# A change to a kernel

A Trainium2 kernel in raw Bass. Each change is traced through the code before it is run; then its result is given, and at the end why.

## The inputs

From the reference program:

~~~python
D_MODEL = 1024
BATCH = 1
SEQ = 256
DEPTH = 2
DEC_BATCH = 8
DEC_SEQ = 4
PAST_LEN = 1024
PAGE_SIZE = 128
N_EVEN = (DEPTH + 1) // 2
N_ODD = DEPTH // 2
HEAD_DIM = 64
N_Q_HEADS = 8
N_KV_HEADS = 2
Q_PER_KV = N_Q_HEADS // N_KV_HEADS
ROT_DIM = HEAD_DIM // 4
ROPE_THETA = 500000.0
N_IDX_HEADS = 4
IDX_DIM = 64
TOPK_MAX = 256
Q_BLOCK = 128
ATTN_DIM = N_Q_HEADS * HEAD_DIM
KV_DIM = N_KV_HEADS * HEAD_DIM
CONV_DIM = D_MODEL // 2
CONV_W = 3
IN_EVEN_SIZES = (ATTN_DIM, KV_DIM, KV_DIM, N_IDX_HEADS * IDX_DIM, IDX_DIM, N_IDX_HEADS, CONV_DIM, CONV_DIM, CONV_DIM)
IN_EVEN_DIM = sum(IN_EVEN_SIZES)
IN_EVEN_SPLITS = tuple(int(c) for c in np.cumsum(IN_EVEN_SIZES)[:-1])
OUT_EVEN_DIM = ATTN_DIM + CONV_DIM
RWKV_HEAD = 64
RWKV_HEADS = D_MODEL // RWKV_HEAD
LORA_W = 64
LORA_A = 64
LORA_G = 128
GN_EPS = 64e-5
D_FF = 2816
N_EXPERTS = 8
TOP_K_EXPERTS = 2
RMS_EPS = 1e-6
kernel_name = 'dsa_shortconv_rwkv7_moe_step'
~~~

The reference program's inputs, by name, type and shape:

~~~text
x_prompt: float32 [1, 256, 1024]
x_sample: float32 [8, 4, 1024]
cache_k: float32 [1, 80, 128, 2, 64]
cache_v: float32 [1, 80, 128, 2, 64]
cache_idx_k: float32 [1, 80, 128, 64]
state_conv: float32 [1, 8, 2, 512]
state_shift: float32 [1, 8, 1024]
state_wkv: float32 [1, 8, 16, 64, 64]
page_table: int32 [8, 8]
norm_mix_even: float32 [1, 1024]
w_in_even: float32 [1, 1024, 2628]
conv_w: float32 [1, 3, 512]
w_out_even: float32 [1, 1024, 1024]
norm_ffn_even: float32 [1, 1024]
ffn_gate: float32 [1, 1024, 2816]
ffn_up: float32 [1, 1024, 2816]
ffn_down: float32 [1, 2816, 1024]
norm_mix_odd: float32 [1, 1024]
rwkv_mu: float32 [1, 6, 1024]
rwkv_w_rkv: float32 [1, 3, 1024, 1024]
rwkv_w0: float32 [1, 1024]
rwkv_w1: float32 [1, 1024, 64]
rwkv_w2: float32 [1, 64, 1024]
rwkv_a0: float32 [1, 1024]
rwkv_a1: float32 [1, 1024, 64]
rwkv_a2: float32 [1, 64, 1024]
rwkv_g1: float32 [1, 1024, 128]
rwkv_g2: float32 [1, 128, 1024]
rwkv_k_k: float32 [1, 1024]
rwkv_k_a: float32 [1, 1024]
rwkv_r_k: float32 [1, 16, 64]
rwkv_ln_w: float32 [1, 1024]
rwkv_ln_b: float32 [1, 1024]
rwkv_w_o: float32 [1, 1024, 1024]
norm_ffn_odd: float32 [1, 1024]
moe_router: float32 [1, 1024, 8]
moe_gate: float32 [1, 8, 1024, 2816]
moe_up: float32 [1, 8, 1024, 2816]
moe_down: float32 [1, 8, 2816, 1024]
norm_final: float32 [1024]
~~~

## The kernel

This version passes the check below. Parts that the changes do not touch are left out, as marked.

~~~python
from contextlib import ExitStack
import numpy as np
import concourse.bass as bass
from concourse import mybir
F32 = mybir.dt.float32
I32 = mybir.dt.int32
U32 = mybir.dt.uint32
ALU = mybir.AluOpType
ACT = mybir.ActivationFunctionType
AX = mybir.AxisListType
P = 128
D = 1024
# ... lines 13 to 16 left out
T = TP + NS
# ... lines 18 to 58 left out
def constants():
    p = np.arange(P)
    c = {}
    c["ident"] = np.eye(P)
# ... lines 63 to 124 left out
NCOL = _at
# ... lines 126 to 165 left out
def build(nc, I, O):
# ... lines 167 to 186 left out
    cst = sbt("cst", [P, NCOL])
    C = {k: cst[:, a:b] for k, (a, b) in COL.items()}
    vecT = sbt("vecT", [P, 2 * P + 64])
    xT = sbt("xT", [P, KC, T])
# ... lines 191 to 193 left out
    bk = [nc.alloc_psum_tensor(f"bk{i}", [P, 512], F32) for i in range(8)]
# ... lines 195 to 292 left out
    rmask = sbt("rmask", [P, T], at=starts["cst"] + 4 * COL["cos"][0])
    rn = sbt("rn", [P, T], at=starts["rs"])
    head_of = sbt("head_of", [P, 2, 2, HD], at=starts["cst"] + 4 * COL["sin"][0])
# ... lines 296 to 355 left out
    w_rt = sbt("w_rt", [P, KC, NE], at=starts["cst"] + 4 * (COL["causal"][1] - KC * NE))
    gain_f = sbt("gain_f", [P, D], at=starts["cst"] + 4 * COL["cos"][0])
# ... lines 358 to 380 left out
    got = sbt("got", [P, 2, D], at=starts["xT"])
# ... lines 382 to 385 left out
    in_slot = sbt("in_slot", [P, 3, NE * CAP], at=starts["xT"])
    assert ends["in_slot"] <= starts["ms"]
    slot_no = sbt("slot_no", [P, P], at=starts["xT"])
# ... lines 389 to 409 left out
    dve_chain, pool_chain = sem("dve_chain"), sem("pool_chain")
# ... lines 411 to 520 left out
    mm = nc.tensor.matmul
# ... lines 522 to 601 left out
    def _(sp):
        HEAD_COLS = COL["ones"][1]
        sp.dma_start(cst[:, 0:HEAD_COLS], I["consts"][:, 0:HEAD_COLS]).then_inc(ident_in, 16)
        for h in range(2):
            sp.dma_start(xT[:, 4 * h:4 * h + 4], I["xT"][:, 4 * h:4 * h + 4]).then_inc(xT_in[h], 16)
# ... lines 607 to 612 left out
        sp.dma_start(cst[:, HEAD_COLS:], I["consts"][:, HEAD_COLS:]).then_inc(cst_in, 16)
# ... lines 614 to 668 left out
    def _(pe):
# ... lines 670 to 692 left out
        def turn_ikeys(bs):
            for b in bs:
# ... lines 695 to 697 left out
                for m in range(TOK // 2):
                    last = nc.tensor.transpose(bk[(0, 5)[b % 2]][:, m * P:(m + 1) * P],
                                               ik_pages[:, b, 2 * m:2 * m + 2].rearrange("p a d -> p (a d)"), C["ident"])
                last.then_inc(ikT_mm, 1)
        def turn_keys(n):
# ... lines 703 to 708 left out
            for m in range(4):
                last = nc.tensor.transpose(bk[(0, 5)[half]][:, m * P:(m + 1) * P], k_pages[:, b, 4 * half + m], C["ident"])
# ... lines 711 to 750 left out
        for i, (t0, tn) in enumerate(TILES):
            last = nc.tensor.transpose(bk[4][0:tn, 8 * i:8 * i + NIH], iwT[:, t0:t0 + tn], C["ident"][0:NIH, 0:NIH])
# ... lines 753 to 804 left out
        for i, (t0, tn) in enumerate(TILES):
            for m, part in enumerate((rp[:, RK], raw[:, 8], rp[:, RIK])):
                last = nc.tensor.transpose(bk[1 + i][0:tn, m * P:(m + 1) * P], part[:, t0:t0 + tn], C["ident"])
# ... lines 808 to 832 left out
        for o in range(2):
            pe.wait_ge(pp_ok, o + 1)
            pe.wait_ge(sp_ok, 2)
            for s in range(o + 1):
                for h in range(NQ):
# ... lines 838 to 840 left out
                    last = nc.tensor.transpose(bk[turned_banks[n // 4 % 4]][:, (n % 4) * P:(n % 4 + 1) * P],
                                               probs[:, o, h, s * P:(s + 1) * P], C["ident"])
# ... lines 843 to 878 left out
        def turn_probs(g):
# ... lines 880 to 883 left out
            for n in range(9):
# ... lines 885 to 887 left out
                last = nc.tensor.transpose(bk[o][0:w_, at:at + P], att_s[:, g, n * P:n * P + w_], C["ident"])
# ... lines 889 to 916 left out
        for c in range(4):
            last = nc.tensor.transpose(bk[4][0:2 + 2 * NB, c * P:(c + 1) * P], u_last[:, c], C["ident"])
        last.then_inc(turn_mm, 1)
        for g in range(2):
            pe.wait_ge(small_dve, done_at[f"o{g}"])
            pe.wait_ge(psT_ok, 2)
            last = nc.tensor.transpose(bk[2][:, P * g:P * g + P], o_rows[:, g], C["ident"])
# ... lines 924 to 933 left out
        for a in range(2):
            last = nc.tensor.transpose(bk[0][:, P * a:P * a + P], os_rows[:, a], C["ident"])
# ... lines 936 to 994 left out
        for c in range(KC):
            last = nc.tensor.transpose(bk[(5, 0)[c // 4]][0:1 + NB, (c % 4) * P:(c % 4 + 1) * P], e_last[:, c], C["ident"])
# ... lines 997 to 1061 left out
        def turn(name, src):
            x, y = bank_of[name]
            for hp in range(KC):
                last = nc.tensor.transpose(bk[(x, y)[hp // 4]][:, (hp % 4) * P:(hp % 4 + 1) * P], src(hp), C["ident"])
# ... lines 1066 to 1068 left out
        def turn_s(src, rows_):
            for hp in range(KC):
                last = nc.tensor.transpose(bk[6 + hp // 4][0:rows_, (hp % 4) * P:(hp % 4 + 1) * P], src[:, hp],
                                           C["ident"][0:P, 0:P])
# ... lines 1073 to 1136 left out
        for i, (name, before) in enumerate((("B0", "A1"), ("B1", "W0"), ("K0", "W1"), ("K1", "B0"))):
# ... lines 1138 to 1271 left out
                    mm(bk[K_BANKS[hp][odd]][half_(par ^ odd), 0:HALF_NB], C["ident64"][r],
                       Ss[r, hp].rearrange("p (j o v) -> p o j v", o=2, v=HD)[:, odd], start=True, stop=False,
                       skip_group_check=True)
            for b in range(NB):
                odd, at = b % 2, b // 2 * HD
                for par in range(2):
                    r = half_(par)
                    last = mm(bk[K_BANKS[hp][odd]][half_(par ^ odd), at:at + HD], BKm[r, hp, b], Zs[r, hp],
                              start=False, stop=True, skip_group_check=True)
            last.then_inc(sm_mm, 1)
        turned(pe, "y0")
        new_state(0)
        turned(pe, "y1")
        new_state(1)
        turned_s(pe, "y")
        new_state(2)
        for hp in range(3, KC):
            turned_s(pe, f"K{hp - 3}")
            new_state(hp)
        def turn_y(c, i):
            t0, tn = TILES[i]
            if i < 2:
                return nc.tensor.transpose(bk[yT_bank(c)][:, t0:t0 + tn], y_rows[:, i, c * P:(c + 1) * P], C["ident"])
            r = slice(NS * (c // 2), NS * (c // 2) + NS)
            return nc.tensor.transpose(bk[yT_bank(c)][:, t0:t0 + tn], y_s[r, P * (c % 2):P * (c % 2) + P], C["ident"][r, r])
        pe.wait_ge(gn_pool, gp_at["n0"])
        pe.wait_ge(gn_dve, gd_at["n2"])
        for c in range(4):
            if c % 2 == 0:
                turned_s(pe, f"K{c // 2 + 5}")
            turn_y(c, 0)
            turn_y(c, 2)
        pe.wait_ge(gn_dve, gd_at["n1"])
        for c in range(KC):
            if c >= 4:
                if c < 6:
                    turned_s(pe, "K7")
                elif c == 6:
                    pe.wait_ge(gn_act, ga_at["z2"])
                else:
                    pe.wait_ge(*oT_at[3])
                turn_y(c, 0)
                turn_y(c, 2)
            turn_y(c, 1).then_inc(yT_mm, 1)
        def projected(c):
            if c == 4:
                pe.wait_ge(tk_ok, 3)
            pe.wait_ge(om_ok, KC + c + 1)
            for i, (t0, tn) in enumerate(TILES):
                last = nc.tensor.transpose(bk[i][0:tn, P * (c % 4):P * (c % 4) + P], xT[:, c, t0:t0 + tn], C["ident"])
                if c % 4 == 3:
                    last.then_inc(tk_mm, 1)
            pe.wait_ge(xn_ok, 2 * KC + 2 + c + 1)
            mm(bk[3][0:NE, 0:T], w_rt[:, c], x_g[:, c % 2], start=c == 0, stop=c == KC - 1).then_inc(lg_mm, 1)
        for c in range(KC):
            if c >= 4:
                pe.wait_ge(om_ok, KC + c - 3)
            pe.wait_ge(slot_in[(n0 + c) % RING], landed[n0 + c])
            w = ro[c][:, :].rearrange("p (k n) -> p k n", k=KC)
            for k in range(KC):
                if c == 0:
                    pe.wait_ge(*oT_at[k])
                last = mm(bk[OUT_BANK(c)][:, 0:T], w[:, k], gT[:, k], start=k == 0, stop=k == KC - 1)
            last.then_inc(om_mm, 1)
            if c == 1:
                pe.wait_ge(s_ok, 4)
                turned(pe, "c3")
                for hp in range(KC):
                    last = nc.tensor.transpose(bk[bank_of["c3"][hp // 4]][0:HD, (hp % 4) * P:(hp % 4 + 1) * P],
                                               Sp[:, 1, hp], C["ident"])
                last.then_inc(turn_mm, 1)
            if c == 2:
                pe.wait_ge(turn_ok, 4)
                pe.wait_ge(rt_in, 32)
                projected(0)
            if c >= 2:
                projected(c - 1)
        projected(KC - 1)
        n0 += KC
        pe.wait_ge(gn_dve, gd_at["lgT"])
# ... lines 1352 to 1357 stand in the diff
            for j in range(i + 1):
                jn = TILES[j][1]
                last = mm(bk[0][0:tn, NE * i:NE * i + NE], C["before" if j == i else "ones"][0:jn, 0:tn], sel[0:jn, j],
                          start=j == 0, stop=j == i)
        for j in range(3):
# ... lines 1363 to 1368 stand in the diff
                in_parts = xr[:, i].rearrange("p (k q d) -> p q k d", k=KC, q=4)
                for g in range(3):
                    for q in range(4):
                        last = mm(gate_bk[g // 2][32 * q:32 * q + 32, 256 * (g % 2):256 * (g % 2) + 256],
                                  pick[:, i, 32 * g:32 * g + 32], in_parts[:, q],
                                  start=i == 0 and g != 1, stop=i == 2, skip_group_check=True)
            last.then_inc(xe_mm, 1)
        def token_of_slot(blk):
            pe.wait_ge(in_slot_ok, blk + (IDX_OK + 1))
            for i in range(3):
                slots = in_slot[:, i].rearrange("p (e g s) -> p g e s", g=3, s=32)
                for g in range(3):
                    last = mm(down_bk[0][32 * g:32 * g + 32, 0:NE * 32], token_no[:, i], slots[:, g], start=i == 0, stop=i == 2)
            last.then_inc(row_mm, 1)
        def scatter(blk, g):
            i, half = SCATTER[g]
            if g == 0:
                pe.wait_ge(gt_ok, blk + 1)
                pe.wait_ge(ye_ok, blk * (2 * NE) + 2 * NE)
            if g == 1:
                pe.wait_ge(scaled_mix_then_ye, blk * (2 * NE) + MIXED + 2 * NE)
            if g >= 3:
                pe.wait_ge(sc_ok, blk * 6 + 6 + g - 2)
            t0, tn = TILES[i]
            for q in range(tn // 32):
                at = 32 * (q + half * (i == 2))
                last = mm(up_bk[g % 3][at:at + 32, :], giveT[:, t0 + 32 * q:t0 + 32 * q + 32],
                          ye[:, 512 * half:512 * half + 512], start=True, stop=True)
            last.then_inc(sc_mm, 1)
        def piece(blk, e, ph, i):
            landed_, base, step = piece_in(PART_OF[ph], i)
            pe.wait_ge(landed_, blk * (2 * NE * step) + (base + step * (2 * e + ph // 3 + 1)))
        def widen(blk, e, ph, banks, done, before_k):
            for k in range(KC):
                before_k(k)
                piece(blk, e, ph, k)
                for g in range(3):
                    for c in range(4):
                        last = mm(banks[g][32 * c:32 * c + 32, 0:FQ], xe[:, k, 32 * g:32 * g + 32],
                                  parts[PART_OF[ph]][:, FH * k + FQ * c:FH * k + FQ * c + FQ],
                                  start=k == 0, stop=k == KC - 1)
                    if k == KC - 1:
                        last.then_inc(done, 1)
                if k < KC - 1:
                    last.then_inc(piece_use, 1)
        def narrow(blk, e, ph, half):
            for m in range(NM):
                for i in range((D * m) // FH + (m > 0), (D * m + D - 1) // FH + 1):
                    piece(blk, e, ph, i)
                for g in range(3):
                    if m == 0:
                        pe.wait_ge(hid_ok, blk * (6 * NE) + FC + 6 * e + 3 * half + g + 1)
                    for q in range(4):
                        last = mm(down_bk[g // 2][32 * q:32 * q + 32, 256 * (g % 2):256 * (g % 2) + 256],
                                  hidT[:, half, g, 32 * m:32 * m + 32],
                                  parts[PART_OF[ph]][:, D * m + 256 * q:D * m + 256 * q + 256],
                                  start=half == 0 and m == 0 and g != 1, stop=half == 1 and m == NM - 1,
                                  skip_group_check=True)
                if m < NM - 1:
                    last.then_inc(piece_use, 1)
            last.then_inc(down_mm, 1)
        def expert(blk, e):
            def gate0_k(k):
                if k == 0:
                    pe.wait_ge(xe_ok, blk * (2 * NE) + 2 * e + 2)
                    pe.wait_ge(silu_ok, blk * (6 * NE) + FC + 6 * e)
            def up0_k(k):
                if k == 0 and e == 0:
                    pe.wait_ge(sc_ok, blk * 6 + 6)
            def gate1_k(k):
                if k == 0:
                    pe.wait_ge(silu_ok, blk * (6 * NE) + FC + 6 * e + 3)
            def up1_k(k):
                if k == 0:
                    pe.wait_ge(hid_ok, blk * (6 * NE) + FC + 6 * e + 3)
            widen(blk, e, 0, gate_bk, gu_mm, gate0_k)
            widen(blk, e, 1, up_bk, up_mm, up0_k)
            if e == 0:
                token_of_slot(blk)
            widen(blk, e, 2, gate_bk, gu_mm, gate1_k)
            widen(blk, e, 3, up_bk, up_mm, up1_k)
            if e:
                pe.wait_ge(ye_ok, blk * (2 * NE) + 2 * e)
                pe.wait_ge(scaled_mix_then_ye, blk * (2 * NE) + MIXED + 2 * e)
            else:
                pe.wait_ge(row_ok, blk * 3 + (SEL_OK + 1))
            narrow(blk, e, 4, 0)
            if e == LAST:
                pe.wait_ge(silu_ok, blk * (6 * NE) + FC + 6 * e + 6)
                pe.wait_ge(pick_ok, blk + 2)
                for i, (t0, tn) in enumerate(TILES):
                    last = nc.tensor.transpose(gate_bk[2][0:CAP, t0:t0 + tn], give[0:tn, i], C["ident"][0:tn, 0:tn])
                last.then_inc(gt_mm, 1)
            narrow(blk, e, 5, 1)
        pe.wait_ge(blocks_ok, 1)
        n_blocks = pe.value_load(blocks[0:1, 0:1], min_val=1, max_val=T // CAP)
# ... lines 1465 to 1470 stand in the diff
            for g in range(6):
                scatter(blk, g)
    @block.scalar
    def _(act):
        act.wait_ge(small_dve, done_at["ones"])
        nc.scalar.copy(rstd[:], ss[:])
        act.dma_start(pg_rep[:], I["pages"]).then_inc(ids_in, 16)
        act.dma_start(vecT[:], I["vectors"]).then_inc(vec_in, 16)
        for c in range(KC):
            act.wait_ge(xT_in[c // 4], 16)
            nc.scalar.activation(sq0[:, c], xT[:, c], ACT.Square).then_inc(ss_ok, 1)
        def in_raw(j):
            act.wait_ge(job_mm, j + 1)
            if j == 0:
                nc.scalar.copy(raw[0:HD, 0], bk[1][0:HD, 0:T])
                nc.scalar.copy(raw[HD:P, 0], bk[1][0:HD, 0:T])
                nc.scalar.copy(iwT[:], bk[1][HD:HD + NIH, 0:T]).then_inc(job_ok, 1)
            else:
                nc.scalar.copy(raw[:, j], bk[1 + j % 3][:, 0:T]).then_inc(job_ok, 1)
        def ikeys(bs):
            for b in bs:
                act.wait_ge(ikT_mm, b + 1)
                nc.scalar.copy(ikeysT[:, b], bk[(0, 5)[b % 2]][:]).then_inc(ikT_ok, 1)
        def conv_in(j):
            act.wait_ge(job_mm, j + 1)
            m = j - N_ATT
            nc.scalar.copy(ccb[:, m % 3, m // 3], bk[1 + j % 3][:, 0:T]).then_inc(job_ok, 1)
        def exps(i):
            n = P * (i + 1)
            act.wait_ge(shift_ok, i + 1)
            for h in range(NQ):
                nc.scalar.activation(probs[:, i, h, 0:n], probs[:, i, h, 0:n], ACT.Exp, bias=mxp[:, i, h:h + 1],
                                     accum_out=smp[:, i, h:h + 1]).then_inc(expp_ok, 1)
        def shares(i):
            n = P * (i + 1)
            act.wait_ge(small_dve, done_at[f"sum{i}"])
            for h in range(NQ):
                last = nc.scalar.activation(probs[:, i, h, 0:n], probs[:, i, h, 0:n], ACT.Copy, scale=smp[:, i, h:h + 1])
            last.then_inc(pp_ok, 1)
        in_raw(0)
        act.wait_ge(small_dve, done_at["ms0"])
        nc.scalar.activation(rs[:], ms[:], ACT.Sqrt)
        nc.scalar.activation(rstd[:], ss[:], ACT.Sqrt).then_inc(sq0_ok, 1)
        in_raw(1)
        in_raw(2)
        ikeys(range(0, 8))
        act.wait_ge(small_mm, small_at["iw"])
        act.wait_ge(small_dve, done_at["rs2"])
        for i, (t0, tn) in enumerate(TILES):
            last = nc.scalar.activation(iw[0:tn, i, :], bk[4][0:tn, 8 * i:8 * i + NIH], ACT.Copy, scale=rstd16[0:tn, i:i + 1])
        last.then_inc(iw_ok, 1)
        for j in range(3, N_ATT):
            in_raw(j)
        for n in range(2 * NB):
            act.wait_ge(kT_mm, n + 1)
            nc.scalar.copy(keysT[:, n // 2, 512 * (n % 2):512 * (n % 2) + 512], bk[(0, 5)[n % 2]][:]).then_inc(kT_ok, 1)
        act.wait_ge(turn_mm, 1)
        for i, (t0, tn) in enumerate(TILES):
            nc.scalar.copy(rows[0:tn, i, 0], bk[1 + i][0:tn, 0:P])
            nc.scalar.activation(rows[0:tn, i, 1], bk[1 + i][0:tn, P:2 * P], ACT.Copy, scale=rstd[0:tn, i:i + 1])
            last = nc.scalar.copy(rows[0:tn, i, 2], bk[1 + i][0:tn, 2 * P:3 * P])
        last.then_inc(turn_ok, 1)
        for g in range(2):
            act.wait_ge(qk_mm, g + 1)
            for half in range(2):
                last = nc.scalar.copy(att_s[:, g, 512 * half:512 * half + 512], bk[((6, 7), (0, 5))[g][half]][:])
            last.then_inc(qk_ok, 1)
        act.wait_ge(qk_mm, 3)
        nc.scalar.copy(att_s[:, :, PAST:NK], bk[4][:, 96:96 + 2 * TS].rearrange("p (g t) -> p g t", g=2)).then_inc(qk_ok, 1)
        act.wait_ge(turn_ok, 1)
        act.dma_start(O["v_sample"][0].rearrange("b t g d -> (b t) (g d)"), rows[0:NS, 2, 1, 0:P]).then_inc(temp_out, 16)
        for name, m, w_ in (("k", 0, P), ("v", 1, P), ("idx_k", 2, HD)):
            flat_p = O[name + "_prompt"][0, 0].rearrange("(i p) g d -> p i (g d)", p=P) if m < 2 \
                else O[name + "_prompt"][0, 0].rearrange("(i p) d -> p i d", p=P)
            flat_s = O[name + "_sample"][0].rearrange("b t g d -> (b t) (g d)") if m < 2 \
                else O[name + "_sample"][0].rearrange("b t d -> (b t) d")
            act.dma_start(flat_p, rows[:, 0:2, m, 0:w_]).then_inc(out_done, 16)
            if m != 1:
                act.dma_start(flat_s, rows[0:NS, 2, m, 0:w_]).then_inc(out_done, 16)
        conv_in(9)
# ... lines 1551 to 1588 left out
        rms_act(act, 0, xT, sq1)
# ... lines 1590 to 1595 left out
        for c in range(KC):
            act.wait_ge(down_ok, c + 1)
            nc.scalar.activation(sq2[:, c], xT[:, c], ACT.Square).then_inc(sq_ok, 1)
# ... lines 1599 to 1813 left out
    def _(dve):
# ... lines 1815 to 1821 left out
        for c in range(KC):
            dve.wait_ge(xT_in[c // 4], 16)
            g_ = VEC["norm_mix_even"] + c
            V.tensor_scalar(xg[:, c], xT[:, c], vecT[:, g_:g_ + 1], None, ALU.mult).then_inc(xg_ok, 1)
# ... lines 1826 to 1976 left out
        for i in range(4):
            last = V.tensor_tensor(xT[:, 2 * i:2 * i + 2, 0:TP], xT[:, 2 * i:2 * i + 2, 0:TP],
# ... lines 1979 to 1982 left out
        for c in range(KC):
            V.tensor_tensor(xn1[:, c, 0:TP], xT[:, c, 0:TP], gain1[:, c].broadcast_to([P, TP]), ALU.mult)
# ... lines 1985 to 1999 left out
        x_s = xT[:, :, TP:T].rearrange("p (q a) t -> p a q t", a=2)
# ... lines 2001 to 2004 left out
        V.tensor_tensor(xn1[:, :, TP:T], xT[:, :, TP:T], gain1.broadcast_to([P, KC, NS]), ALU.mult).then_inc(xn_ok, KC)
# ... lines 2006 to 2017 left out
        def gained(c):
            g_ = VEC["norm_mix_odd"] + c
            V.tensor_scalar(xg2[:, c, 0:T], xT[:, c], vecT[:, g_:g_ + 1], None, ALU.mult).then_inc(xn_ok, 1)
        V.memset(prev[:, :, 0:1], 0.0)
        for half in range(2):
            dve.wait_ge(down_mm, (half + 1) * (FC // 2))
            for c in range(4):
                o = (4, 5, 6, 7)[c] if half == 0 else c
                V.tensor_tensor(xT[:, 4 * half + c], xT[:, 4 * half + c], bk[o][:, 0:T], ALU.add).then_inc(down_ok, 1)
# ... lines 2027 to 2070 left out
        for c in range(4):
            r = quarter(c)
            V.tensor_copy(head_of[r].rearrange("p h a v -> p (h a) v"),
                          C["ident"][r, 32 * c + 12:32 * c + 16].unsqueeze(2).broadcast_to([32, 4, HD]))
# ... lines 2075 to 2311 left out
        for c in range(KC):
            dve.wait_ge(om_mm, KC + c + 1)
            V.tensor_tensor(xT[:, c], xT[:, c], bk[OUT_BANK(c)][:, 0:T], ALU.add).then_inc(om_ok, 1)
# ... lines 2315 to 2318 left out
            V.tensor_scalar(x_g[:, c % 2], xT[:, c], vecT[:, g_:g_ + 1], None, ALU.mult).then_inc(xn_ok, 1)
# ... lines 2320 to 2374 left out
        def rows_of_slots(blk):
            dve.wait_ge(row_mm, blk + (IDX_MM + 1))
            for g in range(3):
                r = slice(32 * g, 32 * g + 32)
                last = V.tensor_tensor(slot_mine[r], bk[6][r, 0:NE * 32].rearrange("p (e s) -> p e s", e=NE),
                                       C["ident"][r, r].unsqueeze(1).broadcast_to([32, NE, 32]), ALU.mult)
# ... lines 2381 to 2452 left out
        link(V.tensor_tensor(slot_no[:], C["ident"], C["slots"], ALU.mult))
# ... lines 2454 to 2688 left out
def laid_out(inputs):
# ... lines 2690 to 2696 left out
    arrays["xT"] = np.ascontiguousarray(x.reshape(T, KC, P).transpose(2, 1, 0))
# ... lines 2698 to 2715 left out
    arrays, I, O = {}, {}, {}
    for name, a in laid_out(inputs).items():
        arrays[f"in_{name}"] = a
        I[name] = nc.dram_tensor(f"in_{name}", a.shape, mybir.dt.from_np(a.dtype), kind="ExternalInput").ap()
# ... lines 2720 to 2726 left out
~~~

## The check

Each version is built for the chip and then run in the instruction-level simulator with its race detector on. The run must end, and the outputs must be finite and agree with the reference within bounds. A version can fail by a data race, a semaphore race, a deadlock, NaN or inf, wrong values, a read of memory that it has not written, or a refusal by the build. The simulator fills memory that was never written with NaN and refuses most reads of bytes that still belong to an earlier tile.

## Change 1, to the kernel above

~~~diff
--- before.py
+++ after.py
@@ -1352,6 +1352,10 @@
         for i, (t0, tn) in enumerate(TILES):
             last = nc.tensor.transpose(bk[3][0:tn, T + NE * i:T + NE * i + NE], lgT[:, t0:t0 + tn], C["ident"][0:NE, 0:NE])
         last.then_inc(lg_mm, 1)
+        def unused_products(n):
+            for i in range(n):
+                mm(bk[5][:, 0:T], C["ident"], xT[:, i], start=True, stop=True)
+        unused_products(3)
         pe.wait_ge(sel2_ok, 1)
         pe.wait_ge(tk_ok, 6)
         for i, (t0, tn) in enumerate(TILES):
@@ -1363,6 +1367,7 @@
             jn = TILES[j][1]
             last = mm(bk[0][0:1, 4 * NE:5 * NE], C["ones"][0:jn, 0:1], sel[0:jn, j], start=j == 0, stop=j == 2)
         last.then_inc(rank_mm, 1)
+        unused_products(2)
         gate_bk, up_bk, down_bk = bk[0:3], bk[3:6], bk[6:8]
         def gather():
             for i in range(3):
@@ -1465,6 +1470,7 @@
         pe.wait_ge(lg_mm, KC + 1)
         pe.wait_ge(pick_ok, 1)
         gather()
+        unused_products(3)
         with pe.Fori(0, n_blocks) as blk:
             for e in range(NE):
                 expert(blk, e)
~~~

### Trace

1. The diff. Hunk 1 adds `unused_products(n)`, fp32 matmuls from `C["ident"]` and `xT[:, i]` into `bk[5][:, 0:T]`, and calls it with 3 after the `lgT` transposes, before `pe.wait_ge(sel2_ok, 1)`. Hunk 2 calls it with 2 after `last.then_inc(rank_mm, 1)`. Hunk 3 calls it with 3 after `gather()`, before the `Fori`. No semaphore, tag or allocation changes.

2. Shapes. T = 256 + 32 = 288 columns, 1152 bytes, inside one 2 KiB bank. The stationary operand is [128, 128], the moving one [128, 288], both in SBUF and both fp32. The output is PSUM fp32. The operands are legal, and the ident columns are still used by later printed transposes, so their contents stand.

3. Accumulation bits. Each added product has `start=True, stop=True`, and clears bits in bank 5 only. Is a group open there? The rank sums use bank 0. `gather` uses `gate_bk[g // 2]`, banks 0 and 1. The next printed user of bank 5 is `up_bk[2]` in `widen(blk, e, 1, ...)`, which starts with `start=k == 0`. No open group is disturbed.

4. Bank 5 against other engines. The out-projection loop waits `om_ok, KC + c - 3` for c >= 4, which fits four rotating banks. `projected(7)` waits `om_ok >= 8 + 7 + 1 = 16`, so every DVE add from `bk[OUT_BANK(c)]` has finished. Turning of `c3` is covered by `turn_ok, 4` at c == 2. Later, `rows_of_slots` reads bank 6. Readers of bank 5 in `widen` phase 1 follow `up_mm`, raised after the added products; the Trainium skill's TensorE page says matmuls start and complete in program order. No bank conflict appears in the printed lines.

5. Who last wrote `xT` as activations? DVE's `V.tensor_tensor(xT[:, c], xT[:, c], bk[OUT_BANK(c)]...)` with `om_ok`. At 16 all eight chunks are written, so the first product has initialised, finite data.

6. Who writes those bytes afterwards? Three names sit at `starts["xT"]`. `slot_no` is [P, 128], 512 bytes, inside chunk 0 (bytes 0 to 1151). `in_slot` is [P, 3, NE * CAP]; with T // CAP = 3, CAP is 96 and a row is 3 * 768 * 4 = 9216 bytes, exactly the 8 * 288 * 4 of `xT`. `got` takes 2 * 1024 * 4 = 8192 bytes. The added reads cover bytes 0 to 3455 with n = 3, and 0 to 2303 with n = 2.

7. Before the change, the last printed PE read of `xT` was the transpose in `projected(7)`, announced by `tk_mm`. A writer of the aliases needs only that and the DVE reads. Do the added reads raise anything that a writer could wait for? None has its own `then_inc`. The first three are covered by the later `rank_mm`, the next two by `xe_mm` of `gather()`, and the last three by nothing before `gu_mm` of expert 0.

8. `link(V.tensor_tensor(slot_no[:], C["ident"], C["slots"], ALU.mult))` on DVE takes constants only, so its data needs no PE result. If it runs before the `rank_mm` wait, it meets the first call; if after, the second or third. PE waits `sel2_ok`, `tk_ok` and `pick_ok`; these order other engines' work before PE, not PE reads before a later DVE write. The waits above line 2452 are left out.

9. `in_slot` for block 0. `token_of_slot(0)` waits `in_slot_ok >= IDX_OK + 1` only after two `widen` phases. So `in_slot` has its own signal, separate from `pick_ok`, and may be filled while PE is in the third call. That fill covers bytes 0 to 3455. Only a wait on `gu_mm` or later would protect the third call, yet the fill needs only rank and selection data. Its lines are left out.

10. Values. Bank 5 is overwritten before any printed read, so stale `xT` contents do not reach an output. A wait cycle is impossible since no wait is added.

11. Weighing. Bank 5 closes through `om_ok` 16 and PE order. The SBUF side does not: `xT` is dead storage reused by `slot_no` and `in_slot`, and no signal tells their writers that the added reads are over. The expected first failure is a data race between a PE read of `xT[:, 0:3]` and a DVE write of an alias; the omitted waits leave some doubt.

Verdict before the run: it fails with a data race (chance of passing: 14 in 100).

### Result

The version failed with a data race.

~~~text
RaceCondition: Single-core race (core 0)
WRITE(slot_no_238) without proper synchronization with prior op READ(xT_62) which is PE instruction #3530, but this WRITE is only synchronized with PE instructions through #3529.
Prior Instruction I-6320 :  PE Matmult out=[dt.float32@bk5_set:[[512, 128], [1, 288]]] in=[dt.float32@xT_62_set:[[2304, 128], [1, 288]], dt.float32@cst_60_set:[[2946, 128], [1, 128]]] start_tensor_calc=True stop_tensor_calc=True tile_size=(128, 128) tile_position=(0, 0) 
Current Instruction I-14590 : DVE TensorTensor out=[dt.float32@slot_no_238_set:[[128, 128], [1, 128]]] in=[dt.float32@cst_60_set:[[2946, 128], [1, 128]], dt.float32@cst_60_set+2818:[[2946, 128], [1, 128]]] op=AluOpType.mult  update:S[dve_chain]++1
~~~

## Trying a fix

Steps 6 to 8 found it: `READ(xT_62)`, PE #3530, is a product with `i == 0`; DVE's `slot_no_238` write is ordered only through #3529. The call stays unidentified. Reading `C["ident"]` instead clears `slot_no`, `in_slot` and `got` at all three calls.

~~~diff
--- before.py
+++ after.py
@@ -1355,5 +1355,6 @@
         def unused_products(n):
             for i in range(n):
-                mm(bk[5][:, 0:T], C["ident"], xT[:, i], start=True, stop=True)
+                for t0, tn in TILES:
+                    mm(bk[5][:, t0:t0 + tn], C["ident"], C["ident"][:, 0:tn], start=True, stop=True)
         unused_products(3)
         pe.wait_ge(sel2_ok, 1)
~~~

The added products no longer read reused bytes: later transposes still need `C["ident"]`, so it stays intact. `TILES` keeps all T output columns of bank 5 with at most 128 ident columns per product, and each product is its own group. No semaphore count or space changes. The remaining risk is a left-out access to bank 5 that the first race hid; `om_ok` at 16 and the `turn_ok` wait make that unlikely. Chance of passing: 91 in 100.

The patched version passed the check.

The run confirms that the `xT` read was the failing access; it does not show which call raced, and the patched version was not run on a chip. The patch cures the fault: no added product reads reused bytes, and no order is added. It gives up `xT` as operand and makes eight products into 24 narrower ones. One helper serves all three calls, so no other place needs mending.

## Why change 1 failed

The message's rule is that a write must be ordered after every earlier read of its bytes; the aliasing comes from the code. Before the change, the last printed PE reads of `xT` came ahead of signals such as `tk_mm`.

On a chip the unordered pair is real, but it can spoil only a product in `bk[5]` that no printed line reads before `widen` restarts the bank with `start=k == 0`. By the code the outputs would be unharmed; such a chip run was not run.

The trace in hindsight. Steps 6 and 8 decided it, and both hold.

Step 11 is false in "no signal tells their writers that the added reads are over": `rank_mm` follows the first three and `xe_mm` the next two, as step 7 says. Step 7 is false about the last three: `widen` puts `last.then_inc(piece_use, 1)` on PE products from k = 0 on, before it raises `gu_mm`, so `piece_use` is the first signal after them. Step 9's "Only a wait on `gu_mm` or later would protect the third call" is false for the same reason.

Step 4 rested on the unprinted `OUT_BANK` and `bank_of`. Step 8 left the DVE waits open, and step 9 left open the lines that fill `in_slot`, whose engine is not printed. The failing run settles `slot_no`, not `in_slot`.

To carry over. When a late read of a buffer is added, list every name allocated over the same bytes and check that each later write to those bytes is ordered after the new read, for example by program order where that suffices, by a wait, or by a chain of waits. A wait on a signal from the instruction before the read does not give that order by itself.
